# A change to a kernel

A Trainium2 kernel in raw Bass. Each change is traced through the code before it is run; then its result is given, and at the end why.

## The inputs

From the reference program:

~~~python
D_MODEL = 1024
BATCH = 1
SEQ = 256
DEPTH = 2
CHUNK = 64
Q_BLOCK = 128
EPS = 1e-6
A_HEADS = 4
A_QK_DIM = 32
A_V_DIM = 64
B_HEADS = 6
B_DIM = 64
CONV_WIDTH = 4
C_HEADS = 6
C_Q_LORA = 192
C_KV_LORA = 128
C_NOPE = 64
C_ROPE = 32
C_V_DIM = 64
ROPE_THETA = 10000.0
D_MIX = A_HEADS * A_V_DIM + B_HEADS * B_DIM + C_HEADS * C_V_DIM
IN_SIZES = (A_HEADS * A_QK_DIM, A_HEADS * A_QK_DIM, A_HEADS * A_QK_DIM, A_HEADS * A_QK_DIM, A_HEADS * A_V_DIM,
            B_HEADS * B_DIM, B_HEADS * B_DIM, B_HEADS * B_DIM, B_HEADS * B_DIM, B_HEADS, B_HEADS,
            C_Q_LORA, C_KV_LORA, C_ROPE)
IN_WIDTH = sum(IN_SIZES)
D_FF = 3584
N_EXPERTS = 8
TOP_K = 2
EXPERT_BLOCK = 256
kernel_name = "hybrid_hymba_diff_mlstm_mla_moe_block"
~~~

## The kernel

This version passes the check below. Parts that the changes do not touch are left out, as marked.

~~~python
from contextlib import ExitStack
import numpy as np
import concourse.bass as bass
from concourse import mybir
F32 = mybir.dt.float32
F32R = mybir.dt.float32r
I32 = mybir.dt.int32
U32 = mybir.dt.uint32
ALU = mybir.AluOpType
ACT = mybir.ActivationFunctionType
AX = mybir.AxisListType
P = 128
T, D, L = 256, 1024, 2
TB = T // P
KD = D // P
CHUNK, EPS = 64, 1e-6
AH, AQ, AV = 4, 32, 64
BH, BD, CW = 6, 64, 4
CH, CQL, CKV, CN, CR, CV = 6, 192, 128, 64, 32, 64
FF, NE = 3584, 8
# ... lines 21 to 26 left out
ARENA = 23808
SLOTS, SW = 7, 256
FT = FF // P
STAGES = FT // 2
EARLY = SLOTS - D // SW
USES = 3 * STAGES
SPLITS = 5
# ... lines 34 to 39 stand in the diff
TWO_PI = 2.0 * np.pi
PI_1 = 6.28125
PI_2 = float(np.float32(np.floor((TWO_PI - PI_1) * 2 ** 22) / 2 ** 22))
PI_3 = float(np.float32(TWO_PI - PI_1 - PI_2))
PI_LOW = 3.1415925
def const_table():
    t = np.zeros((P, C_END), np.float32)
# ... lines 47 to 61 left out
def weight_uses():
# ... lines 63 to 67 left out
    def mixer(l):
# ... lines 69 to 94 left out
def pack_weights(inputs):
# ... lines 96 to 99 left out
    parts = []
# ... lines 101 to 182 left out
def build(nc, ap, out, ypairs):
# ... lines 184 to 187 left out
    expert_at = {u: i for i, u in enumerate(expert_list)}
# ... lines 189 to 195 left out
    with ExitStack() as ctx:
        def sb(name, shape, dt=F32):
            return ctx.enter_context(nc.sbuf_tensor(name, shape, dt))
        def ps(name, shape):
            return ctx.enter_context(nc.psum_tensor(name, shape, F32))
        def sem(name):
            return ctx.enter_context(nc.semaphore(name))
        Y = ps("Y", [P, 4, 512])
        PG = ps("PG", [P, 2, 512])
        TRB = ps("TRB", [P, 2, 512])
        pj = [Y[:, 0, :], Y[:, 1, :]]
        sc = [Y[:, 2, :], Y[:, 3, :], PG[:, 0, :], PG[:, 1, :]]
        tr = [TRB[:, 0, :], TRB[:, 1, :]]
        Yf = Y[:, :, :].rearrange("p b c -> p (b c)")
        Yk = Yf.rearrange("p (k t) -> p k t", k=KD)
        with nc.sbuf_tensor("ring_parts", [P, SLOTS, KD * SW], F32R) as ring_parts:
            pass
        ring = sb("ring", [P, SLOTS, KD, SW])
        xT = sb("xT", [P, KD, T])
        hT = sb("hT", [P, KD, T])
        with nc.sbuf_tensor("scr_parts", [P, KD * T], F32R) as scr_parts:
            pass
# ... lines 218 to 227 stand in the diff
        ccol = sb("ccol", [P, KD, 32])
        s4 = sb("s4", [P, T])
        arow = sb("arow", [P, 2, SW])
        prow = arow[:, :, 0:P]
        meps = sb("meps", [P, TB])
        root_ = sb("root_", [P, TB])
        diag = sb("diag", [P, TB, P])
        mod = sb("mod", [P, 2 * L, 24])
        gs = sb("gs", [P, 2 * L, KD])
        gg = sb("gg", [P, 2 * L, KD])
# ... lines 238 to 242 left out
        gdr = sb("gdr", [P, L])
        gd = sb("gd", [P, L])
        bg = sb("bg", [BH, L, 2])
        rbias = sb("rbias", [P, NE])
        wr = sb("wr", [P, KD, 32])
# ... lines 248 to 259 stand in the diff
        rden = sb("rden", [P, 12])
        aK = sb("aK", [P, 12])
        em = sb("em", [P, 12])
        nm = sb("nm", [P, 14, 2])
        se = sb("se", [P, 14, 2])
        rc = sb("rc", [P, 14, 2])
        with nc.sbuf_tensor("parts", [P, ARENA], F32R) as parts:
            pass
        arena = sb("arena", [P, ARENA])
        cnt = sb("cnt", [P, NE], I32)
        first = sb("first", [P, NE], I32)
        ix8 = sb("ix8", [P, TB, NE], U32)
        row_of = sb("row_of", [P, 2 * TB], U32)
        top = {"mixer": 0, "dense": PARTS, "ffn": 0}
        def cut(user, *dims):
            n = int(np.prod(dims))
            a = arena[:, top[user]:top[user] + n]
            top[user] += n
            return shaped(a, *dims)
        def shaped(a, *dims):
            if len(dims) == 2:
                a = a.rearrange("p (a b) -> p a b", a=dims[0])
            if len(dims) == 3:
                a = a.rearrange("p (a b c) -> p a b c", a=dims[0], b=dims[1])
            return a
        wuq = cut("mixer", 2, CH * (CN + CR))
        wukv = cut("mixer", CH * (CN + CV))
        qkA = cut("mixer", 4, T)
        va = cut("mixer", TB, AH * AV)
# ... lines 289 to 315 left out
        sg = cut("dense", 2, T)
        act_parts = parts[:, 0:4 * T].rearrange("p (a b t) -> p a b t", a=2, b=2)
        act_hi, act_lo = act_parts[:, 0, :, :], act_parts[:, 1, :, :]
        w_parts = [parts[:, 4 * T + i * KD * SW:4 * T + (i + 1) * KD * SW] for i in range(2 * SPLITS)]
        w_hi, w_lo = w_parts[:SPLITS], w_parts[SPLITS:]
        h_hi, h_lo = h_parts[:, 0, :, :], h_parts[:, 1, :, :]
        def cut_parts(user, *dims):
            at = top[user]
# ... lines 324 to 334 stand in the diff
        actT = cut("ffn", 2, 2, P)
        at_hi = shaped(parts[:, at_at:top["ffn"]], 2, 2, P)
        at_lo = cut_parts("ffn", 2, 2, P)
        xs = cut("ffn", KD * PAIRS + PAIRS)
        lg = cut("ffn", TB, NE)
        mx8 = cut("ffn", TB, NE)
        ixf = cut("ffn", TB, NE)
        gt2 = cut("ffn", TB, 4)
        oh = cut("ffn", TB, 2, NE)
        ohp = cut("ffn", TB, 2, NE)
        Mm = cut("ffn", TB, NE)
        pos = cut("ffn", TB, NE)
        total = cut("ffn", NE)
        upto = cut("ffn", NE)
        zero8 = cut("ffn", NE)
# ... lines 350 to 355 stand in the diff
        y1 = scr.rearrange("p k t -> p (k t)").rearrange("p (b d) -> p b d", b=TB)
        y2 = tok
        ring_at = top["ffn"]
        ring_e = [ring[:, (n_before + i) % SLOTS, :, :] for i in range(SLOTS)] + [cut("ffn", KD, SW) for _ in range(SLOTS_E - SLOTS)]
        w_lo_e = [ring_parts[:, (n_before + i) % SLOTS, :] for i in range(SLOTS)]
        w_lo_e += [parts[:, ring_at + i * KD * SW:ring_at + (i + 1) * KD * SW] for i in range(SLOTS_E - SLOTS)]
        diag8 = ring_e[SLOTS][:, :, 0:P]
        assert max(top.values()) <= ARENA, top
        ident = con[:, C_ID:C_ID + P]
        tri = con[:, C_TRI:C_TRI + P]
        caus = con[:, C_CAUS:C_CAUS + P]
        iota = con[:, C_IOTA:C_IOTA + PAIRS]
        strip_sum = con[:, C_SEL:C_SEL + NE]
        gn = pcol[:, 0, 0:64].rearrange("p (l s k) -> p l s k", l=L, s=4)
        wc = pcol[:, 0, 64:112].rearrange("p (l j i) -> p l j i", l=L, j=CW)
        bc = pcol[:, 0, 112:124].rearrange("p (l i) -> p l i", l=L)
# ... lines 372 to 398 left out
        landed_e = [sem(f"landed_e{i}") for i in range(SLOTS_E)]
# ... lines 400 to 444 left out
        gu_full = sem("gu_full")
        silu_done = sem("silu_done")
        act_ready = sem("act_ready")
        down_done = sem("down_done")
# ... lines 449 to 458 left out
        xe_ready = sem("xe_ready")
# ... lines 460 to 464 left out
        y_summed = sem("y_summed")
        ysq_ready = sem("ysq_ready")
        msq_ready = sem("msq_ready")
        end_rstd = sem("end_rstd")
        conv_hi = sem("conv_hi")
# ... lines 470 to 479 stand in the diff
        xg_banks = [PG[:, 0, :], PG[:, 1, :], Y[:, 0, :], Y[:, 1, :], Y[:, 2, :], Y[:, 3, :]] + tr
        xtok_banks = [[PG[:, 0, :], PG[:, 1, :]], tr]
        KINDS = ("gate", "up", "down")
        def dense_use(kind, s):
# ... lines 484 to 525 left out
        def blocks(n):
            return [(j, min(P, n - j * P)) for j in range((n + P - 1) // P)]
        def gate_up_of(m, u):
            w = SW if m > 32 else P
            if m == P:
                return PG[:, u % 2, 0:w], PG[:, u % 2, w:2 * w], slice(0, P), w
            return PG[0:P // 2, u % 2, 0:w], PG[P // 2:P, u % 2, 0:w], slice(P // 2, P), w
        def turned_of(m, u):
            bank = tr[u % 2]
            if m == 32:
                return bank[:, P // 2:P].rearrange("p (f t) -> p f t", f=2)
            return bank[:, 0:2 * P].rearrange("p (f t) -> p f t", f=2)[:, :, P - m:P]
        def units(n):
            bl = blocks(n)
            return [(s * len(bl) + j, s, j, m) for s in range(STAGES) for j, m in bl]
        def outputs(j, m):
            if m == P:
                return [(Y[:, 2 * j + h, :], h * 512, 512) for h in range(2)]
            n = P // m
            w = D // n
            return [(Y[i * m:(i + 1) * m, 2 * j + 2 * i // n, 0:w], i * w, w) for i in range(n)]
        def at_unit(e, n, u):
            return e * FT + (FT + (u + 1) * (2 // len(blocks(n))))
        def at_own(e, n, u):
            return e * FT + (u + 1) * (2 // len(blocks(n)))
        def turns(n):
            bl = [(j, m) for j, m in blocks(n)]
            return [(i, j, m) for i, (j, m) in enumerate(sorted(bl, key=lambda x: x[1]))]
# ... lines 554 to 563 left out
        def _(sp):
# ... lines 565 to 573 left out
            for u, (kind, a, b) in enumerate(uses):
# ... lines 575 to 577 left out
                slot = ring[:, slot_of[u], :, :]
                if n < KD * SW:
                    slot = slot[:, :, 0:n // KD]
                else:
                    slot = slot.rearrange("p k c -> p (k c)")
# ... lines 583 to 587 left out
            def expert_use(i, e):
                slot = ring_e[i % SLOTS_E].rearrange("p k c -> p (k c)")
# ... lines 590 to 613 left out
        def _(pe):
# ... lines 615 to 679 left out
            def split_product(out_, w, x, c, first, last):
# ... lines 681 to 683 left out
                return mm(out_, w_lo[w][:, c], x[0], start=False, stop=last,
                          skip_group_check=True)
# ... lines 686 to 703 left out
            def mixer(l):
                def slot(name, c):
# ... lines 706 to 888 left out
                for h in range(BH):
                    bank = take_sc((("w", h), l))
                    sel = ident[0:BH, h:h + 1].to_broadcast([BH, P])
# ... lines 892 to 894 left out
                    mm(bank[:, T:T + P], ident, caus, start=False, stop=True,
                       skip_group_check=True).then_inc(sc_full, 1)
# ... lines 897 to 1014 left out
            mm(bank[:, 2 * NE:3 * NE], ones[:, :], Mm[:, 1, :], start=False, stop=True).then_inc(tr_full, 1)
# ... lines 1016 to 1028 left out
            pe.sem_inc(ye_ready, 2)
            def landed_unit(e, *unit):
                i = expert_at[unit]
                pe.wait_ge(landed_e[i % SLOTS_E], e * (16 * USES // SLOTS_E) + 16 * (i // SLOTS_E + 1))
                return ring_e[i % SLOTS_E].rearrange("p k c -> p (k c)")
            def turn(e, n, u, m):
                pe.wait_ge(act_ready, at_unit(e, n, u))
                if u >= 2:
                    pe.wait_ge(at_ready, at_own(e, n, u - 2))
                r, width = gate_up_of(m, u)[2:]
# ... lines 1039 to 1041 left out
                last.then_inc(tp_full, 2 // len(blocks(n)))
            def expert_whole(e, n):
                def gate_up(s):
                    w = [landed_unit(e, "gu", s, h).rearrange("p (k c) -> p k c", k=KD // 2) for h in range(2)]
                    if s >= 2:
                        pe.wait_ge(act_ready, at_unit(e, n, s - 2))
                    bank = PG[:, s % 2, :]
                    width = gate_up_of(n, s)[3]
# ... lines 1050 to 1053 left out
                    last.then_inc(gu_full, 2)
                def down(s):
                    w = landed_unit(e, "down", s).rearrange("p (f c) -> p f c", f=2)
                    pe.wait_ge(at_ready, at_own(e, n, s))
                    if s == 0:
                        pe.wait_ge(ye_ready, e * 2 + 2)
                    for f in range(2):
                        for o, c, width in outputs(0, n):
                            last = mm(o, actT[:, s % 2, f, 0:n], w[:, f, c:c + width],
                                      start=(s == 0 and f == 0), stop=(s == STAGES - 1 and f == 1))
                    last.then_inc(down_done, 2)
                for i in range(STAGES + 2):
                    if i < STAGES:
                        gate_up(i)
                    if 1 <= i <= STAGES:
                        turn(e, n, i - 1, n)
# ... lines 1070 to 1098 stand in the diff
                                      start=(opens and k == 0), stop=(closes and k == KD // 2 - 1))
# ... lines 1100 to 1109 stand in the diff
                        if u >= 2:
# ... lines 1111 to 1139 stand in the diff
                                last = mm(o, a[:, u % 2, f, :], w[:, f, c:c + width],
                                          start=(opens and s == 0 and f == 0), stop=(closes and s == STAGES - 1 and f == 1))
# ... lines 1142 to 1182 stand in the diff
                    last = nc.tensor.transpose(xtok_banks[b][k // 4][:, (k % 4) * P:(k % 4 + 1) * P],
                                               xT[:, k, b * P:(b + 1) * P], ident)
            last.then_inc(end_full, 1)
            pe.wait_ge(ye_ready, 2 * NE + 2)
            pe.wait_ge(diag8_ready, KD)
# ... lines 1188 to 1191 left out
        def _(act_e):
            ae = act_e
            def run(out_, in_, func, **kw):
                return nc.scalar.activation(out_, in_, func, **kw)
# ... lines 1196 to 1199 left out
            def squares_pre(n):
                for j in range(4):
# ... lines 1202 to 1205 left out
                    run(scr[:, 2 * j:2 * j + 2, :], xT[:, 2 * j:2 * j + 2, :], ACT.Square).then_inc(sq_ready, 1)
            def shift(n):
                for k in range(KD):
                    ae.wait_ge(hx_ready, KD * n + k + 1)
                    run(hT[:, k, :], hT[:, k, :], ACT.Identity, bias=mod[:, n, k:k + 1]).then_inc(h_ready, 1)
            def squares_post(n, ready, value):
                ae.wait_ge(ready, value)
                for j in range(4):
                    run(scr[:, 2 * j:2 * j + 2, :], Yk[:, 2 * j:2 * j + 2, :], ACT.Square).then_inc(sq_ready, 1)
            def ada_rows(third):
# ... lines 1216 to 1219 left out
                run(arow[:, ROW_SLOT[third], :], tr[TR.bank(name)][:, 0:SW], ACT.Copy).then_inc(tr_free[TR.bank(name)], 1)
            def mixer(l):
# ... lines 1222 to 1347 left out
            run(cos[CN:CN + CR, :], cos[CN:CN + CR, :], ACT.Sin).then_inc(rope_set, 1)
# ... lines 1349 to 1353 left out
            def split(d):
# ... lines 1355 to 1358 left out
                run(w_hi[d % SPLITS], ring[:, slot_of[u], :, :].rearrange("p k c -> p (k c)"),
                    ACT.Copy).then_inc(split_hi, 1)
            for i in range(2):
                k = slice(i * KD // 2, (i + 1) * KD // 2)
                ae.wait_ge(h_ready, KD + (i + 1) * KD // 2)
                run(h_hi[:, k, :], hT[:, k, :], ACT.Copy).then_inc(h_hi_ready, 1)
            for d in range(3):
                split(d)
            for t in range(FT):
                ae.wait_ge(gu_full, t + 1)
                if t >= 2:
                    ae.wait_ge(act_ready, t - 1)
                run(sg[:, t % 2, :], PG[:, t % 2, 0:T], ACT.Silu).then_inc(silu_done, 1)
# ... lines 1372 to 1386 left out
            run(gt2[:, :, 1], gt2[:, :, 0], ACT.Exp).then_inc(gap_exp, 1)
            ae.wait_ge(y_full, 4)
            for q in range(4):
                run(htok_hi[:, q // 2, (q % 2) * 512:(q % 2 + 1) * 512], Y[:, q, :], ACT.Copy).then_inc(htok_ready, 1)
            for k in range(0, KD, 2):
                ae.wait_ge(xg_full, k + 1)
                run(xs[:, k * PAIRS:(k + 1) * PAIRS], xg_banks[k], ACT.Copy).then_inc(xs_ready, 1)
            for b in range(TB):
                ae.sem_inc(y_stored[b], 16)
            ae.wait_ge(table_ready, 1)
            ae.wait_ge(xs_ready, KD)
            def silu(e, n, u, m):
                gate, up, r, width = gate_up_of(m, u)
                ae.wait_ge(gu_full, at_unit(e, n, u))
                if u >= 2:
                    ae.wait_ge(act_ready, at_unit(e, n, u - 2))
                run(sgK[r, u % 2, 0:width], gate, ACT.Silu).then_inc(silu_done, 2 // len(blocks(n)))
            def weights_hi(e, q):
                ae.wait_ge(landed_e[q % SLOTS_E], e * (16 * USES // SLOTS_E) + 16 * (q // SLOTS_E + 1))
                if q >= HI:
                    ae.wait_ge(hi_used, e * USES + (q - HI + 1))
                    ae.wait_ge(conv_lo, e * USES + (q - HI + 1))
                run(w_hi_e[q % HI], ring_e[q % SLOTS_E].rearrange("p k c -> p (k c)"), ACT.Copy).then_inc(conv_hi, 1)
            def turned_hi(e, n, u, m):
# ... lines 1411 to 1447 stand in the diff
                for j, m in blocks(n):
                    for piece, c, width in outputs(j, m):
                        if c < D // 2:
                            last = run(yeK[0:m, j, c:c + width], piece, ACT.Copy)
                last.then_inc(ye_ready, 1)
                ae.wait_ge(ye_ready, e * 2 + 4)
                start = ae.value_load(first[0:1, bass.ds(e, 1)], min_val=0, max_val=PAIRS)
                for j, m in blocks(n):
                    ae.dma_start(ypairs[bass.ds(start + j * P, m), :], yeK[0:m, j, :]).then_inc(y_stored[j], 16)
                if len(blocks(n)) == 1:
                    ae.sem_inc(y_stored[1], 16)
            experts(ae, "act", expert)
            for b in range(TB):
                ae.wait_ge(y_back[b], 32)
                run(y1[:, b, :], y1[:, b, :], ACT.Copy, scale=gt2[:, b, 0:1]).then_inc(y1_scaled, 1)
            for b in range(TB):
                ae.wait_ge(y_summed, b + 1)
                run(mixT[:, 4 * b:4 * b + 4, :].rearrange("p k t -> p (k t)"), y2[:, b, :], ACT.Square,
                    accum_out=msq[:, b:b + 1]).then_inc(ysq_ready, 1)
        @block.vector
        def _(ve):
# ... lines 1469 to 1483 left out
            def mean(kind, n):
                bank, free = tr_item(kind, n, "partial")
                V.tensor_copy(s4[:, :], bank[:, 0:T]).then_inc(free, 1)
                bank, free = tr_item(kind, n, "total")
                V.tensor_scalar(meps[:, :], bank[:, 0:TB], 1.0 / (32 * D), EPS, ALU.mult, ALU.add).then_inc(free, 1)
                ve.wait_ge(rstd_ready, RS[(kind, n)] + 1)
                for b in range(TB):
# ... lines 1491 to 1497 stand in the diff
                if n:
                    mean("pre", n)
# ... lines 1500 to 1512 stand in the diff
                    V.tensor_tensor(xT[:, k, :], xT[:, k, :], scr[:, k, :], ALU.add).then_inc(x_updv, 1)
            def ada(third):
                if third is None:
                    return
# ... lines 1517 to 1520 left out
                V.tensor_tensor(mod[:, n, m].rearrange("p (c j) -> p j c", j=2), cols,
                                bada[:, n, m].rearrange("p (c j) -> p j c", j=2), ALU.add).then_inc(free, 1)
# ... lines 1523 to 1529 left out
            def mixer(l):
# ... lines 1531 to 1565 left out
                V.tensor_scalar(ms[:, MS[("c", l)], 0:4], ss[:, :], EPS, None, ALU.add).then_inc(mean_ready, 1)
# ... lines 1567 to 1820 left out
            for q in range(4):
                o = slice((q % 2) * 512, (q % 2 + 1) * 512)
                ve.wait_ge(htok_ready, q + 1)
                V.tensor_tensor(htok_lo[:, q // 2, o], Y[:, q, :], htok_hi[:, q // 2, o].bitcast(F32),
                                ALU.subtract).then_inc(hlo_ready, 1)
# ... lines 1826 to 1846 left out
            for b in range(TB):
                V.scalar_tensor_tensor(sel[:, b, :], iota, slot[:, 2 * b + 1:2 * b + 2], sel[:, b, :].bitcast(F32),
                                       ALU.is_equal, ALU.add).then_inc(sel_ready, 1)
# ... lines 1850 to 1852 left out
            ve.sem_inc(table_ready, 1)
# ... lines 1854 to 1860 left out
            for k in range(1, KD, 2):
                ve.wait_ge(xg_full, k + 1)
                V.tensor_copy(xs[:, k * PAIRS:(k + 1) * PAIRS], xg_banks[k]).then_inc(xs_ready, 1)
            def gated(e, n, u, m):
                gate, up, r, width = gate_up_of(m, u)
                ve.wait_ge(silu_done, at_unit(e, n, u))
                V.tensor_tensor(actK[r, u % 2, 0:width], up, sgK[r, u % 2, 0:width],
                                ALU.mult).then_inc(act_ready, 2 // len(blocks(n)))
            def weights_lo(e, q):
                ve.wait_ge(conv_hi, e * USES + q + 1)
                V.tensor_tensor(w_lo_e[q % SLOTS_E], ring_e[q % SLOTS_E].rearrange("p k c -> p (k c)"),
                                w_hi_e[q % HI].bitcast(F32), ALU.subtract).then_inc(conv_lo, 1)
            def turned_lo(e, n, u, m):
                ve.wait_ge(athi_ready, at_own(e, n, u))
                if u >= 2:
                    ve.wait_ge(down_done, at_unit(e, n, u - 2))
                V.tensor_tensor(at_lo[:, u % 2, :, 0:m], turned_of(m, u), at_hi[:, u % 2, :, 0:m].bitcast(F32),
                                ALU.subtract).then_inc(at_ready, 2 // len(blocks(n)))
            def turned_whole(e, n, u, m):
                ve.wait_ge(tp_full, at_own(e, n, u))
                if u >= 2:
                    ve.wait_ge(down_done, at_unit(e, n, u - 2))
                V.tensor_copy(actT[:, u % 2, :, 0:m], turned_of(m, u)).then_inc(at_ready, 2 // len(blocks(n)))
            def expert_whole(e, n):
                for u, s, j, m in units(n):
                    gated(e, n, u, m)
# ... lines 1887 to 1930 stand in the diff
                for j, m in blocks(n):
                    for piece, c, width in outputs(j, m):
                        if c >= D // 2:
                            last = V.tensor_copy(yeK[0:m, j, c:c + width], piece)
                last.then_inc(ye_ready, 1)
# ... lines 1936 to 1938 left out
            for b in range(TB):
                ve.wait_ge(y1_scaled, b + 1)
                ve.wait_ge(y_back[b], 32)
                V.scalar_tensor_tensor(y2[:, b, :], y2[:, b, :], gt2[:, b, 3:4], y1[:, b, :], ALU.mult,
                                       ALU.add).then_inc(y_summed, 1)
            ve.wait_ge(end_full, 2)
            for b in range(TB):
                ve.wait_ge(ysq_ready, b + 1)
                V.tensor_scalar(msq[:, b:b + 1], msq[:, b:b + 1], 1.0 / D, EPS, ALU.mult, ALU.add).then_inc(msq_ready, 1)
# ... lines 1948 to 1959 left out
        def _(po):
# ... lines 1961 to 1963 left out
            def norm_roots(kind, n):
                po.wait_ge(*tr_done(kind, n, "total"))
                G.tensor_tensor(root_[:, :], meps[:, :], half[:, 0:TB], ALU.pow).then_inc(rstd_ready, 1)
            def update(n):
                for k in range(KD // 2):
                    po.wait_ge(upd_ready, KD * n + k + 1)
                    G.tensor_tensor(xT[:, k, :], xT[:, k, :], scr[:, k, :], ALU.add).then_inc(x_upd, 1)
            def mixer(l):
# ... lines 1972 to 1984 left out
                G.tensor_tensor(qcos[R, CH, :], zT[R, :], cos[R, :], ALU.mult).then_inc(qcos_ready, 1)
# ... lines 1986 to 1990 left out
                G.tensor_scalar(obt, obt, 1.0, 0.5, ALU.add, ALU.mult).then_inc(obt_ready, 1)
# ... lines 1992 to 2050 left out
~~~

## The check

Each version is built for the chip and then run in the instruction-level simulator with its race detector on. The run must end, and the outputs must be finite and agree with the reference within bounds. A version can fail by a data race, a semaphore race, a deadlock, NaN or inf, wrong values, a read of memory that it has not written, or a refusal by the build. The simulator fills memory that was never written with NaN and refuses most reads of bytes that still belong to an earlier tile.

## Change 1, to the kernel above

~~~diff
--- before.py
+++ after.py
@@ -34,6 +34,7 @@
 PARTS = SPLITS * 2 * (D // P) * SW + 4 * T
 NVAR = (32, 64, 128, 160, 192, 256)
 HI = 3
+WIDE = 192
 SLOTS_E = 2 * SLOTS
 C_ID, C_TRI, C_CAUS, C_MU, C_MK, C_IOTA, C_ROT, C_FREQ, C_SEL, C_END = 0, 128, 256, 384, 512, 640, 1152, 1184, 1185, 1193
 PAIRS = 2 * T
@@ -218,10 +219,10 @@
         scr = sb("scr", [P, KD, T])
         with nc.sbuf_tensor("h_parts", [P, 2, KD, T], F32R) as h_parts:
             pass
+        with nc.sbuf_tensor("tok_parts", [P, TB * D], F32R) as tok_parts:
+            pass
         tok = sb("tok", [P, TB, D])
         mixT = sb("mixT", [P, KD, T])
-        with nc.sbuf_tensor("con_parts", [P, C_END], F32R) as con_parts:
-            pass
         con = sb("con", [P, C_END])
         ones = sb("ones", [P, P])
         pcol = sb("pcol", [P, 2, P])
@@ -248,12 +249,9 @@
         ms = sb("ms", [P, 3 * L, 12])
         rs = sb("rs", [P, 3 * L, 12])
         half = sb("half", [P, 12])
-        with nc.sbuf_tensor("rope_parts", [P, 4 * T], F32R) as rope_parts:
-            pass
-        rsb = sb("rsb", [P, T])
-        cos = sb("cos", [P, T])
-        sin = sb("sin", [P, T])
-        posi = sb("posi", [P, T], I32)
+        rope = sb("rope", [P, 4 * T])
+        rsb, cos, sin = (rope[:, i * T:(i + 1) * T] for i in range(3))
+        posi = rope[:, 3 * T:4 * T].bitcast(I32)
         ss = sb("ss", [P, 4])
         red = sb("red", [P, 12])
         den = sb("den", [P, 12])
@@ -324,11 +322,10 @@
             cut(user, *dims)
             return shaped(parts[:, at:top[user]], *dims)
         sel = shaped(parts[:, top["ffn"]:top["ffn"] + TB * PAIRS], TB, PAIRS)
-        w_hi_e = [scr_parts[:, :], h_parts[:, 0, :, :].rearrange("p k t -> p (k t)"), cut_parts("ffn", KD * SW)]
+        w_hi_e = [scr_parts[:, :], tok_parts[:, :], cut_parts("ffn", KD * SW)]
         assert len(w_hi_e) == HI
-        x_hi = [rope_parts[:, :].rearrange("p (k t) -> p k t", k=KD),
-                con_parts[:, C_TRI:C_TRI + KD * P].rearrange("p (k t) -> p k t", k=KD)]
-        x_lo = [h_parts[:, 1, :, j * P:(j + 1) * P] for j in range(TB)]
+        x_hi, x_lo = ([h_parts[:, i, :, j * P:(j + 1) * P] for j in range(TB)] for i in range(2))
+        gate_at = top["ffn"]
         sgK = cut("ffn", 2, SW)
         actK = cut("ffn", 2, SW)
         at_at = top["ffn"]
@@ -350,6 +347,10 @@
         slot = cut("ffn", 2 * TB)
         msq = cut("ffn", TB)
         rstd = cut("ffn", TB)
+        wide_lo = con[:, C_TRI:C_TRI + 4 * WIDE].rearrange("p (b t) -> p b t", b=4)
+        wide_gu = shaped(arena[:, gate_at:gate_at + 4 * WIDE], 2, 2, WIDE)
+        wide_sg = rope[:, 0:2 * WIDE].rearrange("p (f t) -> p f t", f=2)
+        wide_act = rope[:, 2 * WIDE:4 * WIDE].rearrange("p (f t) -> p f t", f=2)
         xe = mixT
         yeK = hT.rearrange("p k t -> p (k t)").rearrange("p (b d) -> p b d", b=TB)
         htok_hi, htok_lo = (h_parts[:, i, :, :].rearrange("p k t -> p (k t)").rearrange("p (b d) -> p b d", b=TB) for i in range(2))
@@ -470,10 +471,10 @@
         conv_lo = sem("conv_lo")
         x_split = sem("x_split")
         hi_used = sem("hi_used")
-        raw_used = sem("raw_used")
         athi_ready = sem("athi_ready")
         tp_full = sem("tp_full")
         at_ready = sem("at_ready")
+        low_copied = sem("low_copied")
         ye_ready = sem("ye_ready")
         out_ready = sem("out_ready")
         out_done = sem("out_done")
@@ -1070,29 +1071,74 @@
                     if i >= 2:
                         down(i - 2)
                 pe.sem_inc(hi_used, USES)
-                pe.sem_inc(raw_used, STAGES)
+            def hi_ready(e, q):
+                pe.wait_ge(conv_hi, e * USES + q + 1)
+            def lo_ready(e, q):
+                pe.wait_ge(conv_lo, e * USES + q + 1)
+            def expert_wide(e, n):
+                banks = [PG[:, 0, :], PG[:, 1, :], tr[0], tr[1]]
+                def gate_up_half(s, h):
+                    q = expert_at["gu", s, h]
+                    hi = w_hi_e[q % HI].rearrange("p (k g f c) -> p k f g c", k=KD // 2, g=2, f=2)
+                    lo = w_lo_e[q % SLOTS_E].rearrange("p (k g f c) -> p k f g c", k=KD // 2, g=2, f=2)
+                    hi_ready(e, q)
+                    for i, bank in enumerate(banks):
+                        both = bank[:, 0:2 * n].rearrange("p (v t) -> p v t", v=2)
+                        for k in range(KD // 2):
+                            last = mm(both, hi[:, k, i // 2, i % 2, :], h_parts[:, :, h * KD // 2 + k, 0:n],
+                                      start=(h == 0 and k == 0), stop=False, skip_group_check=True)
+                    last.then_inc(hi_used, 1)
+                    lo_ready(e, q)
+                    for i, bank in enumerate(banks):
+                        for k in range(KD // 2):
+                            last = mm(bank[:, 0:n], lo[:, k, i // 2, i % 2, :], h_parts[:, 0, h * KD // 2 + k, 0:n],
+                                      start=False, stop=(h == 1 and k == KD // 2 - 1), skip_group_check=True)
+                    if h == 1:
+                        last.then_inc(gu_full, 2)
+                def down_rest(s):
+                    w = landed_unit(e, "down", s).rearrange("p (f c) -> p f c", f=2)
+                    pe.wait_ge(act_ready, e * FT + FT + 2 * s + 2)
+                    if s == 0:
+                        pe.wait_ge(ye_ready, e * 2 + 2)
+                    for f in range(2):
+                        for o, c, width in outputs(1, n - P):
+                            last = mm(o, wide_act[:, f, P:n], w[:, f, c:c + width],
+                                      start=(s == 0 and f == 0), stop=(s == STAGES - 1 and f == 1))
+                    last.then_inc(down_done, 1)
+                def down_part(s, a, w, opens=False, closes=False):
+                    w = w.rearrange("p (f c) -> p f c", f=2)
+                    for f in range(2):
+                        for o, c, width in outputs(0, P):
+                            last = mm(o, a[:, s % 2, f, :], w[:, f, c:c + width],
+                                      start=(opens and s == 0 and f == 0), stop=(closes and s == STAGES - 1 and f == 1))
+                    return last
+                def down(s):
+                    q = expert_at["down", s]
+                    hi_ready(e, q)
+                    pe.wait_ge(at_ready, e * FT + 2 * s + 2)
+                    down_part(s, at_hi, w_hi_e[q % HI], opens=True)
+                    down_part(s, at_lo, w_hi_e[q % HI]).then_inc(hi_used, 1)
+                    lo_ready(e, q)
+                    down_part(s, at_hi, w_lo_e[q % SLOTS_E], closes=True).then_inc(down_done, 1)
+                pe.wait_ge(x_split, e * 4 + 4)
+                for s in range(STAGES + 1):
+                    if s < STAGES:
+                        if s:
+                            pe.wait_ge(act_ready, e * FT + FT + 2 * s - 1)
+                        gate_up_half(s, 0)
+                    if s:
+                        down_rest(s - 1)
+                    if s < STAGES:
+                        gate_up_half(s, 1)
+                    if s:
+                        down(s - 1)
+                pe.sem_inc(tp_full, FT)
             def expert_split(e, n):
                 bl = turns(n)
                 step = 2 // len(bl)
-                whole = [b for b in bl if b[2] < P]
-                parted = [b for b in bl if b[2] == P]
-                def hi_ready(q):
-                    pe.wait_ge(conv_hi, e * USES + q + 1)
-                def lo_ready(q):
-                    pe.wait_ge(conv_lo, e * USES + q + 1)
-                def gate_up_whole(s, h):
-                    w = landed_unit(e, "gu", s, h).rearrange("p (k c) -> p k c", k=KD // 2)
-                    for i, j, m in whole:
-                        width = gate_up_of(m, i)[3]
-                        for k in range(KD // 2):
-                            for g in range(P // m):
-                                last = mm(PG[g * m:(g + 1) * m, i, 0:width], xe[:, h * KD // 2 + k, j * P:j * P + m],
-                                          w[:, k, g * width:(g + 1) * width],
-                                          start=(h == 0 and k == 0), stop=(h == 1 and k == KD // 2 - 1))
-                        last.then_inc(*((gu_full, step) if h else (raw_used, 1)))
                 def gate_up_part(s, h, x, w, opens=False, closes=False):
                     w = w.rearrange("p (k c) -> p k c", k=KD // 2)
-                    for i, j, m in parted:
+                    for i, j, m in bl:
                         bank = PG[:, (s * len(bl) + i) % 2, :]
                         for k in range(KD // 2):
                             last = mm(bank, x[j][:, h * KD // 2 + k, :], w[:, k, :],
@@ -1100,10 +1146,6 @@
                         if closes:
                             last.then_inc(gu_full, step)
                     return last
-                def gate_up_low(s, h):
-                    q = expert_at["gu", s, h]
-                    lo_ready(q)
-                    gate_up_part(s, h, x_hi, w_lo_e[q % SLOTS_E], closes=(h == 1))
                 def gate_up(s):
                     for i, j, m in bl:
                         u = s * len(bl) + i
@@ -1111,29 +1153,18 @@
                             pe.wait_ge(act_ready, at_unit(e, n, u - 2))
                     for h in range(2):
                         q = expert_at["gu", s, h]
-                        if whole:
-                            gate_up_whole(s, h)
-                        hi_ready(q)
+                        hi_ready(e, q)
                         if s == 0 and h == 0:
                             pe.wait_ge(x_split, e * 4 + 2)
                         gate_up_part(s, h, x_hi, w_hi_e[q % HI], opens=(h == 0))
                         if s == 0 and h == 0:
                             pe.wait_ge(x_split, e * 4 + 4)
                         gate_up_part(s, h, x_lo, w_hi_e[q % HI]).then_inc(hi_used, 1)
-                        if not whole:
-                            gate_up_low(s, h)
-                def down_whole(s):
-                    w = landed_unit(e, "down", s).rearrange("p (f c) -> p f c", f=2)
-                    for i, j, m in whole:
-                        pe.wait_ge(at_ready, at_own(e, n, s * len(bl) + i))
-                        for f in range(2):
-                            for o, c, width in outputs(j, m):
-                                last = mm(o, actT[:, i, f, 0:m], w[:, f, c:c + width],
-                                          start=(s == 0 and f == 0), stop=(s == STAGES - 1 and f == 1))
-                        last.then_inc(down_done, step)
+                        lo_ready(e, q)
+                        gate_up_part(s, h, x_hi, w_lo_e[q % SLOTS_E], closes=(h == 1))
                 def down_part(s, a, w, opens=False, closes=False):
                     w = w.rearrange("p (f c) -> p f c", f=2)
-                    for i, j, m in parted:
+                    for i, j, m in bl:
                         u = s * len(bl) + i
                         for f in range(2):
                             for o, c, width in outputs(j, m):
@@ -1142,41 +1173,27 @@
                         if closes:
                             last.then_inc(down_done, step)
                     return last
-                def down_low(s):
-                    q = expert_at["down", s]
-                    lo_ready(q)
-                    down_part(s, at_hi, w_lo_e[q % SLOTS_E], closes=True)
                 def down(s):
                     q = expert_at["down", s]
                     if s == 0:
                         pe.wait_ge(ye_ready, e * 2 + 2)
-                    if whole:
-                        down_whole(s)
-                    hi_ready(q)
+                    hi_ready(e, q)
                     pe.wait_ge(at_ready, at_own(e, n, s * len(bl) + len(bl) - 1))
                     down_part(s, at_hi, w_hi_e[q % HI], opens=True)
                     down_part(s, at_lo, w_hi_e[q % HI]).then_inc(hi_used, 1)
-                    if not whole:
-                        down_low(s)
+                    lo_ready(e, q)
+                    down_part(s, at_hi, w_lo_e[q % SLOTS_E], closes=True)
                 for s in range(STAGES + 1):
                     if s < STAGES:
                         gate_up(s)
-                        if whole:
-                            gate_up_low(s, 0)
                     if s:
                         down(s - 1)
-                    if s < STAGES and whole:
-                        gate_up_low(s, 1)
-                    if s and whole:
-                        down_low(s - 1)
                     if s < STAGES:
                         for i, j, m in bl:
                             turn(e, n, s * len(bl) + i, m)
-                if not whole:
-                    pe.sem_inc(raw_used, STAGES)
             def expert(e, n):
                 pe.wait_ge(xe_ready, e + 1)
-                (expert_split if n >= P else expert_whole)(e, n)
+                (expert_whole if n < P else expert_split if n % P == 0 else expert_wide)(e, n)
             experts(pe, "pe", expert)
             for b in range(TB):
                 for k in range(KD):
@@ -1411,37 +1428,53 @@
                 ae.wait_ge(tp_full, at_own(e, n, u))
                 if u >= 2:
                     ae.wait_ge(down_done, at_unit(e, n, u - 2))
-                run(at_hi[:, u % 2, :, 0:m], turned_of(m, u), ACT.Copy).then_inc(athi_ready, 2 // sum(m == P for i, j, m in turns(n)))
+                run(at_hi[:, u % 2, :, 0:m], turned_of(m, u), ACT.Copy).then_inc(athi_ready, 2 // len(blocks(n)))
             def expert_whole(e, n):
                 for u, s, j, m in units(n):
                     silu(e, n, u, m)
                 ae.sem_inc(conv_hi, USES)
                 ae.sem_inc(athi_ready, FT)
+                ae.sem_inc(low_copied, STAGES)
+            def expert_wide(e, n):
+                def evict(s):
+                    ae.wait_ge(gu_full, e * FT + FT + 2 * s + 2)
+                    for i, pair in enumerate((PG, TRB)):
+                        last = run(wide_lo[:, 2 * i:2 * i + 2, 0:n], pair[:, :, n:2 * n], ACT.Copy)
+                    last.then_inc(low_copied, 1)
+                    ae.wait_ge(act_ready, e * FT + FT + 2 * s + 1)
+                    run(wide_sg[:, :, 0:n], wide_gu[:, :, 0, 0:n], ACT.Silu).then_inc(silu_done, 2)
+                    ae.wait_ge(act_ready, e * FT + FT + 2 * s + 2)
+                    run(at_hi[:, s % 2, :, :], wide_act[:, :, 0:P], ACT.Copy).then_inc(athi_ready, 2)
+                for q in range(HI):
+                    weights_hi(e, q)
+                for s in range(STAGES):
+                    if s == 0:
+                        weights_hi(e, expert_at["gu", 1, 1])
+                    elif s < STAGES - 1:
+                        weights_hi(e, expert_at["gu", s + 1, 0])
+                    evict(s)
+                    if 0 < s < STAGES - 1:
+                        weights_hi(e, expert_at["gu", s + 1, 1])
+                    weights_hi(e, expert_at["down", s])
             def expert_split(e, n):
                 bl = turns(n)
-                mixed = bl[0][2] < P
-                done = 2 if mixed else HI + 1
+                done = HI + 1
                 for q in range(done):
                     weights_hi(e, q)
                 for s in range(STAGES):
                     for i, j, m in bl:
                         silu(e, n, s * len(bl) + i, m)
-                        if mixed and i == 0 and s < STAGES - 1:
-                            for h in range(2):
-                                weights_hi(e, expert_at["gu", s + 1, h])
-                    if mixed:
-                        weights_hi(e, expert_at["down", s])
-                    while not mixed and done < min(3 * s + 5, USES):
+                    while done < min(3 * s + 5, USES):
                         weights_hi(e, done)
                         done += 1
                     for i, j, m in bl:
-                        if m == P:
-                            turned_hi(e, n, s * len(bl) + i, m)
-                    if not mixed and done < USES:
+                        turned_hi(e, n, s * len(bl) + i, m)
+                    if done < USES:
                         weights_hi(e, done)
                         done += 1
+                ae.sem_inc(low_copied, STAGES)
             def expert(e, n):
-                (expert_split if n >= P else expert_whole)(e, n)
+                (expert_whole if n < P else expert_split if n % P == 0 else expert_wide)(e, n)
                 ae.wait_ge(down_done, e * FT + 2 * FT)
                 for b in range(TB):
                     ae.wait_ge(y_stored[b], e * 16 + 16)
@@ -1491,7 +1524,7 @@
                     last = V.tensor_scalar(diag[:, b, :], ident, root_[:, b:b + 1], None, ALU.mult)
                 last.then_inc(diag_ready, 1)
                 bank, free = tr_item(kind, n, "laid")
-                V.tensor_copy(rsb[:, :], bank[:, 0:T]).then_inc(free, 1)
+                V.tensor_copy(rsb, bank[:, 0:T]).then_inc(free, 1)
                 ve.wait_ge(*tr_done(kind, n, "laid"))
                 settle()
             def pre(n):
@@ -1500,13 +1533,13 @@
                     ve.wait_ge(x_upd, KD // 2 * n)
                     ve.wait_ge(x_updv, KD // 2 * n)
                 for k in range(KD):
-                    V.scalar_tensor_tensor(hT[:, k, :], xT[:, k, :], gs[:, n, k:k + 1], rsb[:, :],
+                    V.scalar_tensor_tensor(hT[:, k, :], xT[:, k, :], gs[:, n, k:k + 1], rsb,
                                            ALU.mult, ALU.mult).then_inc(hx_ready, 1)
                 ada(ADA_NORM[n])
             def post(n):
                 mean("post", n)
                 for k in range(KD):
-                    V.scalar_tensor_tensor(scr[:, k, :], Yk[:, k, :], gg[:, n, k:k + 1], rsb[:, :],
+                    V.scalar_tensor_tensor(scr[:, k, :], Yk[:, k, :], gg[:, n, k:k + 1], rsb,
                                            ALU.mult, ALU.mult).then_inc(upd_ready, 1)
                 for k in range(KD // 2, KD):
                     ve.wait_ge(upd_ready, KD * n + k + 1)
@@ -1887,44 +1920,64 @@
                     turned_whole(e, n, u, m)
                 ve.sem_inc(conv_lo, USES)
                 ve.sem_inc(x_split, 4)
+            def expert_wide(e, n):
+                ve.wait_ge(xe_ready, e + 1)
+                V.tensor_copy(h_parts[:, 0, :, 0:n], xe[:, :, 0:n]).then_inc(x_split, 2)
+                ve.wait_ge(x_split, e * 4 + 2)
+                V.tensor_tensor(h_parts[:, 1, :, 0:n], xe[:, :, 0:n], h_parts[:, 0, :, 0:n].bitcast(F32),
+                                ALU.subtract).then_inc(x_split, 2)
+                def gated_wide(s):
+                    ve.wait_ge(low_copied, e * STAGES + (s + 1))
+                    for f, pair in enumerate((PG, TRB)):
+                        last = V.tensor_tensor(wide_gu[:, f, :, 0:n], pair[:, :, 0:n], wide_lo[:, 2 * f:2 * f + 2, 0:n], ALU.add)
+                    last.then_inc(act_ready, 1)
+                    ve.wait_ge(silu_done, e * FT + FT + 2 * s + 2)
+                    V.tensor_tensor(wide_act[:, :, 0:n], wide_gu[:, :, 1, 0:n], wide_sg[:, :, 0:n],
+                                    ALU.mult).then_inc(act_ready, 1)
+                    ve.wait_ge(athi_ready, e * FT + 2 * s + 2)
+                    V.tensor_tensor(at_lo[:, s % 2, :, :], wide_act[:, :, 0:P], at_hi[:, s % 2, :, :].bitcast(F32),
+                                    ALU.subtract).then_inc(at_ready, 2)
+                def down_lo(s):
+                    ve.wait_ge(down_done, e * FT + FT + 2 * s + 1)
+                    weights_lo(e, expert_at["down", s])
+                for q in range(HI):
+                    weights_lo(e, q)
+                for s in range(STAGES):
+                    if s == 0:
+                        weights_lo(e, expert_at["gu", 1, 1])
+                    else:
+                        down_lo(s - 1)
+                        if s < STAGES - 1:
+                            weights_lo(e, expert_at["gu", s + 1, 0])
+                    gated_wide(s)
+                    if 0 < s < STAGES - 1:
+                        weights_lo(e, expert_at["gu", s + 1, 1])
+                down_lo(STAGES - 1)
             def expert_split(e, n):
                 bl = turns(n)
-                parted = [b for b in bl if b[2] == P]
-                mixed = len(parted) < len(bl)
                 ve.wait_ge(xe_ready, e + 1)
-                for i, j, m in parted:
-                    V.tensor_copy(x_hi[j], xe[:, :, j * P:(j + 1) * P]).then_inc(x_split, 2 // len(parted))
+                for i, j, m in bl:
+                    V.tensor_copy(x_hi[j], xe[:, :, j * P:(j + 1) * P]).then_inc(x_split, 2 // len(bl))
                 ve.wait_ge(x_split, e * 4 + 2)
-                for i, j, m in parted:
+                for i, j, m in bl:
                     V.tensor_tensor(x_lo[j], xe[:, :, j * P:(j + 1) * P], x_hi[j].bitcast(F32),
-                                    ALU.subtract).then_inc(x_split, 2 // len(parted))
-                done = 0 if mixed else HI + 1
+                                    ALU.subtract).then_inc(x_split, 2 // len(bl))
+                done = HI + 1
                 for q in range(done):
                     weights_lo(e, q)
                 for s in range(STAGES):
-                    if mixed:
-                        ve.wait_ge(raw_used, e * STAGES + (s + 1))
-                        weights_lo(e, expert_at["gu", s, 0])
-                        ve.wait_ge(gu_full, at_unit(e, n, 2 * s))
-                        weights_lo(e, expert_at["gu", s, 1])
                     for i, j, m in bl:
-                        if mixed and i == 1 and s:
-                            ve.wait_ge(down_done, at_unit(e, n, 2 * s - 2))
-                            weights_lo(e, expert_at["down", s - 1])
                         gated(e, n, s * len(bl) + i, m)
-                    while not mixed and done < min(3 * s + 5, USES):
+                    while done < min(3 * s + 5, USES):
                         weights_lo(e, done)
                         done += 1
                     for i, j, m in bl:
-                        (turned_lo if m == P else turned_whole)(e, n, s * len(bl) + i, m)
-                    if not mixed and done < USES:
+                        turned_lo(e, n, s * len(bl) + i, m)
+                    if done < USES:
                         weights_lo(e, done)
                         done += 1
-                if mixed:
-                    ve.wait_ge(down_done, at_unit(e, n, 2 * STAGES - 2))
-                    weights_lo(e, expert_at["down", STAGES - 1])
             def expert(e, n):
-                (expert_split if n >= P else expert_whole)(e, n)
+                (expert_whole if n < P else expert_split if n % P == 0 else expert_wide)(e, n)
                 ve.wait_ge(down_done, e * FT + 2 * FT)
                 for b in range(TB):
                     ve.wait_ge(y_stored[b], e * 16 + 16)
~~~

### Trace

1. Hunks in the diff's order.
   - `WIDE = 192` is added.
   - `tok_parts` [P, TB*D] F32R is opened and closed between `h_parts` and `tok`; `con_parts` is removed.
   - `rsb`, `cos`, `sin`, `posi` become slices of one `rope` [P, 1024].
   - `w_hi_e[1]` moves from `h_parts[:, 0]` to `tok_parts`. `x_hi` moves from rope/con aliases to `h_parts[:, 0]`; `x_lo` stays in `h_parts[:, 1]`.
   - `wide_lo` (in `con`), `wide_gu` (over `sgK`, `actK`), `wide_sg` and `wide_act` (in `rope`) are added.
   - Semaphore `raw_used` goes, `low_copied` comes.
   - PE gets `expert_wide` for n = 160 and 192; `expert_split` loses its mixed paths.
   - ACT and Vector get matching `expert_wide` functions and simplified splits.
   - `rsb[:, :]` becomes `rsb`.

2. Wide layout. `"p (k g f c) -> p k f g c"` over 2048 columns gives k=4, g=2, f=2, c=128. Bank i takes f=i//2 and g=i%2: PG0 is gate f0, PG1 up f0, tr0 gate f1, tr1 up f1. Vector adds `pair[:, :, 0:n]` and `wide_lo[:, 2*f:2*f+2, 0:n]` into `wide_gu[:, f]`, which agrees. The output has 2n = 320 or 384 columns, inside a 512-column bank. `start` falls on the first matmul over all 2n columns, and the low-weight matmuls then add to 0:n with the bits set. Each add has one PSUM input, which is legal.

3. Extents. `wide_gu` takes 768 words from `gate_at`, and `sgK` plus `actK` hold 1024, so `at_hi` is not touched. `wide_lo` covers con columns 128 to 895, within the 128 to 1151 that the old `x_hi` overwrote. `wide_sg` and `wide_act` cover rope 0 to 767 of 1024. `rope` keeps the total size of the four former tensors.

4. Use order in wide. The order is gu00=0, gu01=1, gu10=2, gu11=3, down0=4, gu20=5, gu21=6, down1=7, up to down12=40 and down13=41. ACT converts 0,1,2; 3,4; 5,6,7; at s=12, 38,39,40; at s=13, 41. Vector takes 0,1,2; 3; 4,5,6; then 7,8,9; at the end 40, then 41. PE consumes in the same order. The counts `e * USES + q + 1` match.

5. Can wide deadlock? For s=0, PE needs conv counts 1 and 2, and `gu_full` gains 2. ACT's q=3 needs `hi_used` 1. `low_copied` 1 lets Vector raise `act_ready` to FT+1, ACT raises `silu_done` by 2, Vector reaches FT+2, and ACT and Vector fill `at_hi` and `at_lo`. At s=1 PE waits for FT+1, runs q=2, then `down_rest(0)` gives `down_done` FT+1. `down_lo(0)` waits for exactly that, and down0 follows to FT+2. At s=13 the same thresholds are FT+27 and FT+28. No cycle appears. Totals per expert are 28 for `gu_full`, `act_ready`, `down_done`, `at_ready`, `athi_ready` and `tp_full`, and 42 for `hi_used`. `low_copied` gains 14 in all three variants.

6. Are wide's reuses ordered? `at_hi[:, s % 2]` was last read by `down(s-2)`, issued before the matmul that raises `gu_full` for s. The Trainium skill (TensorE: Matmul & The Clock Gate) states that matmuls complete in program order, so ACT's wait on `gu_full` covers it. `wide_act` at s is written after `low_copied`, which follows that same `gu_full`, issued after `down_rest(s-1)`. PE rewrites PG and TRB only after `act_ready` 2s-1, raised after both Vector adds. These close.

7. Where do the new aliases live? The code writes `with nc.sbuf_tensor("h_parts", ...): pass`, then `with nc.sbuf_tensor("tok_parts", ...): pass`, then `tok = sb("tok", ...)` and `mixT = sb("mixT", ...)`. This is the code's aliasing idiom: a closed tensor gives its address to the next allocation, as `ring_parts`/`ring` and `scr_parts`/`scr` rely on. Call the base A. `h_parts` covers A to A+4096 words per partition (2*8*256). `tok_parts` is then opened at A and covers A to A+2048 (2*1024). `tok` takes A to A+2048 and `mixT` A+2048 to A+4096. Therefore `h_parts[:, 0]` is exactly the bytes of `tok_parts`, and `h_parts[:, 1]` is `mixT`, that is `xe`.

8. Is the `x_lo` alias harmful? It has the same [k, t] layout as `xe`, so the subtraction is element for element in place, on the bytes the former code used. That closes.

9. Does `x_hi` overlap a live buffer? `x_hi[0]` is `h_parts[:, 0, :, 0:128]` and `w_hi_e[1]` is `tok_parts[:, :]`, the same region by step 7. In the kernel before the change, `w_hi_e[1]` held that region while `x_hi` was in rope and con; both now claim it. ACT's `weights_hi(e, 1)` waits only for `landed_e`, because q=1 is below HI, and writes all 2048 words. Vector waits for `xe_ready` and writes `x_hi[j]` with `tensor_copy(...).then_inc(x_split, ...)`. ACT never waits for `x_split`. Vector's only wait on `conv_hi` for q=1 comes later, in `weights_lo(e, 1)`. Nothing orders the two writes within the expert.

10. Could a later event separate the lifetimes? PE reads `x_hi` through stage 13, while `weights_hi` rewrites the region at q=1, 4, 7 and on to 40. Its waits are on `hi_used` and `conv_lo`, for the preceding weight use and not for the end of the x reads. At s=0, h=0, PE's low-weight pass reads `x_hi` after `conv_lo` 1, which does not hold back ACT's q=1 write. Either the weights destroy x or x destroys the weights. Wide has the same conflict through `h_parts[:, :, ..., 0:n]`.

11. Is this path reached? There are 512 pairs over eight experts. `expert_whole` serves only n below 128, in practice variants 32 and 64. Unless every expert gets exactly 64 pairs, one exceeds 64 and needs variant 128 or larger, which runs split or wide. The dispatch lines are left out, but the variant list supports this.

12. Weighing. The wide pipeline's counts and reuse orders hold. The certain fault is the shared region of `w_hi_e[1]` and `x_hi`, first met as an ACT write against a Vector write (and PE reads) with no ordering semaphore. Wrong values would follow too, but the race detector should report the unordered accesses first.

Verdict before the run: it fails with a data race (chance of passing: 6 in 100).

### Result

The version read memory that it had not written, or went out of bounds.

~~~text
RuntimeError: Attempt to read data for sbuf tensor h_parts (id: 12) accessed memory that's potentially conflicting with
  - tok_parts (line 222, 
~~~

## Trying a fix

Step 9 found it: the message's h_parts (id 12) is x_hi in h_parts[:, 0], and its tok_parts, from line 222, is w_hi_e[1] on those bytes. The message is cut there. A repair needs disjoint bytes; two weight buffers, scr_parts and the arena cut, supply them without new space.

~~~diff
--- before.py
+++ after.py
@@ -34,5 +34,5 @@
 PARTS = SPLITS * 2 * (D // P) * SW + 4 * T
 NVAR = (32, 64, 128, 160, 192, 256)
-HI = 3
+HI = 2
 WIDE = 192
 SLOTS_E = 2 * SLOTS
@@ -220,6 +220,4 @@
         with nc.sbuf_tensor("h_parts", [P, 2, KD, T], F32R) as h_parts:
             pass
-        with nc.sbuf_tensor("tok_parts", [P, TB * D], F32R) as tok_parts:
-            pass
         tok = sb("tok", [P, TB, D])
         mixT = sb("mixT", [P, KD, T])
@@ -323,5 +321,5 @@
             return shaped(parts[:, at:top[user]], *dims)
         sel = shaped(parts[:, top["ffn"]:top["ffn"] + TB * PAIRS], TB, PAIRS)
-        w_hi_e = [scr_parts[:, :], tok_parts[:, :], cut_parts("ffn", KD * SW)]
+        w_hi_e = [scr_parts[:, :], cut_parts("ffn", KD * SW)]
         assert len(w_hi_e) == HI
         x_hi, x_lo = ([h_parts[:, i, :, j * P:(j + 1) * P] for j in range(TB)] for i in range(2))
@@ -1446,5 +1444,5 @@
                     ae.wait_ge(act_ready, e * FT + FT + 2 * s + 2)
                     run(at_hi[:, s % 2, :, :], wide_act[:, :, 0:P], ACT.Copy).then_inc(athi_ready, 2)
-                for q in range(HI):
+                for q in range(HI + 1):
                     weights_hi(e, q)
                 for s in range(STAGES):
@@ -1941,5 +1939,5 @@
                     ve.wait_ge(down_done, e * FT + FT + 2 * s + 1)
                     weights_lo(e, expert_at["down", s])
-                for q in range(HI):
+                for q in range(HI + 1):
                     weights_lo(e, q)
                 for s in range(STAGES):
~~~

With HI = 2, x_hi alone holds h_parts[:, 0], and no space is added. The new risk is deadlock: each conversion now waits for one more weight use. Traced orders close: wide still converts 0, 1, 2 before 3, and split's HI + 1 starts with three, its loop fetching 3 and 4 before turned_hi. A left-out use of HI, or a later fault in the untested wide path, remains possible. Chance of passing: 77 in 100.

The patched version passed the check.

The run confirms that the disjoint weight buffers cure the fault, and that waits and counts with two buffers hold in the simulator for the expert sizes that the run took, which are not printed; it was not run on a chip. The cut message does not tell split's `x_hi` from wide's own slice of `h_parts[:, 0]`, as the try does; both share bytes with `tok_parts`. Given up is one conversion buffer, so less lead of ACT over PE. The forecast's "each conversion now waits for one more weight use" is false: `if q >= HI` leaves q = 0 and 1 without such a wait. Both `range(HI)` loops were mended together, untested alone.

## Why change 1 failed

The rule comes from the check: most reads of bytes that still belong to another tile are refused. A write under one name takes the bytes from the other, so two names may share bytes only while their lifetimes are disjoint.

Before the change, `rope_parts` and `con_parts` kept `x_hi` off the weight buffer's bytes; no wait did.

A chip would be harmed too, though not run: q = 1, 4, ..., 40 reuse that slot while `x_hi` is needed through stage 13, so the two cannot both survive.

The trace in hindsight. Steps 7 to 10 found the shared bytes. Step 12 went wrong: "the race detector should report the unordered accesses first". It ranked two reports without following a read across the two names, though the stated check refuses such reads.

The printed code makes one unavoidable. In `expert_split`, PE's `hi_ready(e, q)` for q = 1 means that ACT has already written all of `tok_parts`, and the next `gate_up_part(s, h, x_hi, w_hi_e[q % HI], ...)` reads both operands. Whichever name was written last, one of them crosses names, on every schedule. The missing order between ACT's and Vector's writes is real by the printed waits, but the run printed no race report. Step 12 should have followed that read before it named a report; nothing printed says when the race detector reports.

Step 12's "Wrong values would follow too" is sound. The wide form of the conflict, named in step 10, is the same fault, and the patched version lacks it.

To carry over. When a change adds a name over bytes that another name covers, or moves a buffer onto such bytes, lay out both extents and check that their lifetimes are disjoint. If they are not, follow the first read under one name after a write under the other before forecasting a race.
